# A change to a kernel

A Trainium2 kernel in raw Bass for eight cores. Each change is traced through the code before it is run; then its result is given, and at the end why.

## The inputs

From the reference program:

~~~python
D_MODEL = 1024
BATCH = 8
SEQ = 4096
DEPTH = 1
HEAD_DIM = 64
MIX_WIDTH = D_MODEL
ATT_WIDTH = MIX_WIDTH // 2
CONV_WIDTH = MIX_WIDTH - ATT_WIDTH
N_ATT_HEADS = ATT_WIDTH // HEAD_DIM
N_CONV_GROUPS = CONV_WIDTH // HEAD_DIM
N_GROUPS = N_ATT_HEADS + N_CONV_GROUPS
CONV_K = 3
D_FF = 256 * ((8 * D_MODEL // 3 + 255) // 256)
Q_BLOCK = 128
N_MOD = 9
EPS = 1e-6
IN_COLS = 3 * ATT_WIDTH + N_ATT_HEADS + 3 * CONV_WIDTH
def setup_inputs(seed: int = 0) -> dict:
    key = jax.random.key(seed)
    ks = jax.random.split(key, 20)
    f32 = jnp.float32
    D = D_MODEL
    def nrm(k, shape, fan_in):
        return jax.random.normal(k, shape, f32) * (fan_in ** -0.5)
    def gain(k, n):
        return 1.0 + 0.02 * jax.random.normal(k, (n,), f32)
    return {
        "x": jax.random.normal(ks[0], (BATCH, SEQ, D), f32),
        "c": jax.random.normal(ks[1], (BATCH, D), f32),
        "ada_w": nrm(ks[2], (D, N_MOD * D), D),
        "ada_b": 0.02 * jax.random.normal(ks[3], (N_MOD * D,), f32),
        "norm1_g": gain(ks[4], D),
        "ffn1_w_gate": nrm(ks[5], (D, D_FF), D),
        "ffn1_w_up": nrm(ks[6], (D, D_FF), D),
        "ffn1_w_down": nrm(ks[7], (D_FF, D), D_FF),
        "norm2_g": gain(ks[8], D),
        "w_in": nrm(ks[9], (D, IN_COLS), D),
        "forget_bias": 3.0 + 3.0 * jax.random.uniform(ks[10], (N_ATT_HEADS,), f32),
        "conv_w": nrm(ks[11], (CONV_K, CONV_WIDTH), CONV_K),
        "group_norm_g": gain(ks[12], MIX_WIDTH),
        "w_out": nrm(ks[13], (MIX_WIDTH, D), MIX_WIDTH),
        "norm3_g": gain(ks[14], D),
        "ffn2_w_gate": nrm(ks[15], (D, D_FF), D),
        "ffn2_w_up": nrm(ks[16], (D, D_FF), D),
        "ffn2_w_down": nrm(ks[17], (D_FF, D), D_FF),
        "final_g": gain(ks[18], D),
    }
~~~

## The kernel

This version passes the check below. Parts that the changes do not touch are left out, as marked.

~~~python
from contextlib import ExitStack
import numpy as np
import concourse.bass as bass
import concourse.mybir as mybir
from concourse.bass_utils import run_bass_kernel_spmd
F32 = mybir.dt.float32
BF16 = mybir.dt.bfloat16
AF = mybir.ActivationFunctionType
ALU = mybir.AluOpType
NB = 8
TB = 512
NFC = 22
# ... lines 13 to 20 left out
IN_UNITS = [(0, 256), (256, 256), (512, 256), (768, 256), (1024, 256), (1280, 264),
            (1544, 256), (1800, 256), (2056, 256), (2312, 256), (2568, 256), (2824, 256)]
IN_ORDER = (4, 5, 0, 1, 2, 3, 8, 10, 6, 9, 11, 7)
class Eng:
# ... lines 25 to 27 left out
    def wait_ge(self, sem, n):
        if n > self.seen.get(id(sem), 0):
            self.e.wait_ge(sem, n)
            self.seen[id(sem)] = n
# ... lines 32 to 44 left out
        before = self.until.get(b)
# ... lines 46 to 49 left out
    def tile(self, name):
        return self.banks[self.bank[name]]
WIDE = (0, 1, 2, 3, 4, 5, 6, 7)
FRING = (6, 7)
EARLY = 4
FRING4 = (2, 6, 3, 7)
def build_program():
    nc = bass.Bass("TRN2", target_bir_lowering=False)
    def din(name, shape):
# ... lines 59 to 65 stand in the diff
    w1u_d = din("w1u", [11, 128, 2048])
    w1d_d = din("w1d", [16, 128, 1536])
    win_d = din("win", [12, 128, 2112])
    wout_d = din("wout", [4, 128, 2048])
    w2g_d = din("w2g", [11, 128, 2048])
    w2u_d = din("w2u", [11, 128, 2048])
    w2d_d = din("w2d", [16, 128, 1536])
    out_d = nc.dram_tensor("outc", [NB, 128, 8 * TB], F32, kind="ExternalOutput")
# ... lines 74 to 82 left out
    hm_d = dscr("hms", [NB, 128, 8 * TB])
    with ExitStack() as st:
        base = [nc.sbuf_base + (-nc.sbuf_base) % 64]
        def at(name, off, shape, dt):
            return nc.alloc_sbuf_tensor_at(name, shape, dt, offset=off)
# ... lines 88 to 91 left out
        def sem(name):
            return st.enter_context(nc.semaphore(name))
# ... lines 94 to 96 left out
        KT = at("KT", o_arena, [128, 4, 8 * TB], BF16)
# ... lines 98 to 108 left out
        xb = [at(f"xb{k}", o_xb + 16384 * k, [128, 8, TB], F32) for k in range(2)]
        hT = at("hT", room(8192), [128, 8, TB], BF16)
        o_act = room(22528)
        actT = at("actT", o_act, [128, 12, TB], BF16)
        hF = at("hF", o_act + 12288, [128, 8, TB], BF16)
# ... lines 114 to 120 stand in the diff
        csb = at("csb", o_pt, [128, TB], F32)
        y1 = [at(f"y1{k}", o_pt + 2048 + 2048 * k, [128, TB], F32) for k in range(2)]
        o_osb = room(4096)
        osb = [at(f"osb{k}", o_osb + 2048 * k, [128, TB], F32) for k in range(2)]
        o_sq = room(4096)
        sq = [at(f"sq{k}", (o_sq if k < 4 else o_osb) + 1024 * (k % 4), [128, TB], BF16) for k in range(8)]
        nt = [at(f"nt{k}", room(2048), [128, TB], F32) for k in range(2)]
# ... lines 128 to 134 stand in the diff
        ident_b = at("ident_b", room(256), [128, 128], BF16)
        mean_b = at("mean_b", room(256), [128, 128], BF16)
        blk_b = at("blk_b", room(256), [128, 128], BF16)
# ... lines 138 to 142 left out
        scol = at("scol", room(32), [128, 8], F32)
# ... lines 144 to 156 left out
        sp_ = at("sp", room(128), [128, 4, 8], F32)
        hist = at("hist", room(32), [128, 4, 2], F32)
        assert base[0] <= nc.sbuf_usable_end, (base[0], nc.sbuf_usable_end)
        pbanks = [st.enter_context(nc.psum_tensor(f"pb{k}", [128, 512], F32)) for k in range(8)]
        d_w1 = [sem(f"d_w1{k}") for k in range(22)]
        d_wc1 = [sem(f"d_wc{k}") for k in range(NSLOT1)]
        d_ws1 = [sem(f"d_wsa{k}") for k in range(NSLOT1)]
        d_ws = [sem(f"d_wsb{k}") for k in range(NSLOT)]
# ... lines 165 to 173 stand in the diff
        d_hms = [sem(f"d_hms{k}") for k in range(8)]
        d_hm7 = sem("d_hm7")
        d_hml = sem("d_hml")
        d_out = [sem(f"d_out{k}") for k in range(2)]
        pe_done = sem("pe_done")
        p_const, p_ones = sem("p_const"), sem("p_ones")
        a_scol, a_sq, a_ln, a_rs = sem("a_scol"), sem("a_sq"), sem("a_ln"), sem("a_rs")
        a_h1, a_h2, a_h3 = sem("a_h1"), sem("a_h2"), sem("a_h3")
        a_silu, a_th, a_csb, a_bsb, a_y1 = sem("a_silu"), sem("a_th"), sem("a_csb"), sem("a_bsb"), sem("a_y1")
        a_gsq, a_gln, a_grs, a_q, a_v = sem("a_gsq"), sem("a_gln"), sem("a_grs"), sem("a_q"), sem("a_v")
        a_gcs, a_gcl, a_gcr = sem("a_gcs"), sem("a_gcl"), sem("a_gcr")
        a_ez, a_ez2, a_f, a_p = sem("a_ez"), sem("a_ez2"), sem("a_f"), sem("a_p")
        v_ada, v_modc, v_mods = sem("v_ada"), sem("v_modc"), sem("v_mods")
# ... lines 187 to 189 left out
        v_yT, v_k, v_z, v_v, v_cum, v_g = sem("v_yT"), sem("v_k"), sem("v_z"), sem("v_v"), sem("v_cum"), sem("v_g")
        v_bias, v_po, v_out, v_f, v_gsq = sem("v_bias"), sem("v_po"), sem("v_out"), sem("v_f"), sem("v_gsq")
        G = Banks(pbanks)
# ... lines 193 to 215 left out
        def ada_at(i, t):
            if i == 0:
                return range(32 + 16 * min(t, 11) // 11, 32 + 16 * min(t + 1, 11) // 11)
            if i == 1:
                return range(48 + 32 * t // NFC, 48 + 32 * (t + 1) // NFC)
            t += NFC * (i - 3)
            return range(80 + 64 * max(0, t) // 88, min(144, 80 + 64 * max(0, t + 1) // 88))
        def later(i, t, n):
            return (i + (t + n) // NFC, (t + n) % NFC)
        HALF_AT = {}
        LOAD_AT = {}
        for i_ in range(NB):
            for t_ in range(NFC):
# ... lines 229 to 236 stand in the diff
            norm_no[name] = m
            sq_before[name] = 8 * m
        def tensor_program(e):
            pe = Eng(e)
            def open_group(name, sem, n, bank=None):
                before = G.take(name, G.next(WIDE) if bank is None else bank, sem, n)
                if before is not None:
                    pe.wait_ge(before[0], before[1])
                return G.tile(name)
            def close_group(mm, name):
                mm.then_inc(pe_done, 1)
                G.close(name)
# ... lines 249 to 253 left out
            def unit_used(name, group):
                unit_end[unit_no[name]] = G.end[group]
            def mod_half(n):
                v, hc = n // 2, n % 2
                pe.wait_ge(v_ada, 8 * n + 8)
                ps = open_group(("mod", v, hc), v_modc, n + 1)
                for f in range(4):
                    mm = e.matmul(ps[:, f:f + 1], mod_acc[n % 2][:, f * 128:(f + 1) * 128], ones_f[:, 0:1],
                                  start=True, stop=True)
                close_group(mm, ("mod", v, hc))
            def norm_stats(kind, i):
                m = norm_no[(kind, i)]
                ps = open_group((kind, i), a_ln, m + 1)
                for dc in range(8):
                    pe.wait_ge(a_sq, sq_before[(kind, i)] + dc + 1)
                    mm = e.matmul(ps[:], mean_b[:], sq[dc][:], start=(dc == 0), stop=(dc == 7))
                close_group(mm, (kind, i))
            def ffn1(i):
                for h, (f0, nf) in enumerate(FH):
                    for fc in range(f0, f0 + nf):
                        n = NFC * i + fc
                        for kind, W, sem in (("g1", W1g, a_silu), ("u1", W1u, v_act)):
                            if i == 0 and fc % 2 == 0:
                                pe.wait_ge(d_w1[fc + (kind == "u1")], 16)
                            ps = open_group((kind, i, fc), sem, n + 1)
                            for kc in range(8):
                                pe.wait_ge(a_h1, 8 * i + kc + 1)
                                mm = e.matmul(ps[:], W[:, fc, kc, :], hT[:, kc, :], start=(kc == 0), stop=(kc == 7))
# ... lines 282 to 288 left out
                    for dc in range(8):
                        m = 16 * i + 8 * h + dc
                        ps = open_group(("d1", i, h, dc), v_dn1, m + 1)
# ... lines 292 to 296 left out
                        for j in range(nf):
                            pe.wait_ge(v_act, NFC * i + f0 + j + 1)
                            mm = e.matmul(ps[:], dv[:, j, :], actT[:, j, :], start=(j == 0), stop=(j == nf - 1))
# ... lines 300 to 306 stand in the diff
            def in_proj(i):
                if i > 0:
# ... lines 309 to 311 left out
                for tt in range(4):
                    n = 4 * i + tt
                    for what, wv, nw, sem in (("v0", v0v, 256, a_v), ("v1", v1v, 264, v_v)):
                        ps = open_group((what, i, tt), sem, n + 1)
                        for kc in range(8):
                            if i == 0:
                                pe.wait_ge(a_h1, 8 * NB + kc + 1)
                            mm = e.matmul(ps[:, 0:nw], hT[:, kc, tt * 128:(tt + 1) * 128], wv[:, kc, :],
# ... lines 320 to 323 left out
                for u in range(4):
                    wname = ("in", i, u)
                    wv = unit(wname)[:, 0:2048].rearrange("p (k f) -> p k f", k=8)
                    for s_ in range(2):
                        j = 2 * (u % 2) + s_
                        ps = open_group(("qk", i, u, s_), a_q if u < 2 else v_k, 4 * i + j + 1)
                        for kc in range(8):
                            mm = e.matmul(ps[:], wv[:, kc, s_ * 128:(s_ + 1) * 128], hT[:, kc, :],
# ... lines 332 to 339 left out
                    if u == 2:
# ... lines 341 to 343 left out
                        mm = e.matmul(ps[:, 32:64], ones_f[:], sp_[:].rearrange("p a h -> p (a h)"),
                                      start=True, stop=True)
                        close_group(mm, ("cum", i))
                for cc in range(4):
                    for what, u0, sem in (("C", 8, a_csb), ("X", 10, v_u), ("B", 6, a_bsb)):
                        wname = ("in", i, u0 + cc // 2)
                        wv = unit(wname)[:, 0:2048].rearrange("p (k f) -> p k f", k=8)
                        ps = open_group((what, i, cc), sem, 4 * i + cc + 1)
                        for kc in range(8):
                            mm = e.matmul(ps[:], wv[:, kc, (cc % 2) * 128:(cc % 2 + 1) * 128], hT[:, kc, :],
# ... lines 354 to 356 left out
            def ffn2(i, rings):
                for h, (f0, nf) in enumerate(FH):
                    for j in range(nf):
                        fc = f0 + j
                        n = NFC * i + fc
                        for kind, sem in (("g2", v_sg), ("u2", v_act2)):
                            wname = (kind, i, fc // 2)
                            wv = unit(wname)[:, 0:2048].rearrange("p (k f) -> p k f", k=8)
                            ps = open_group((kind, i, fc), sem, n + 1, G.next(rings[-1]))
                            for kc in range(8):
                                pe.wait_ge(a_h3, 8 * i + kc + 1)
                                mm = e.matmul(ps[:], wv[:, kc, (fc % 2) * 128:(fc % 2 + 1) * 128], hF[:, kc, :],
# ... lines 369 to 373 left out
                    for dc in range(8):
                        wname = ("d2", i, h, dc)
                        dv = unit(wname)[:, 0:nf * 128].rearrange("p (j d) -> p j d", j=nf)
                        ps = open_group(("d2", i, h, dc), v_dn2, 16 * i + 8 * h + dc + 1, G.next(rings[-1]))
                        for j in range(nf):
                            pe.wait_ge(v_act2, NFC * i + f0 + j + 1)
                            mm = e.matmul(ps[:], dv[:, j, :], actT[:, j, :], start=(j == 0), stop=(j == nf - 1))
                            if j == nf - 1:
                                close_group(mm, ("d2", i, h, dc))
                                unit_used(wname, ("d2", i, h, dc))
                            yield ("d2", i, h, dc) if j == nf - 1 else None
# ... lines 385 to 391 stand in the diff
                    while done[0] < upto:
                        name = next(fgen)
                        done[0] += 1
                        if name is not None:
                            closed.setdefault(key, []).append(name)
                def qk(s):
                    pr, kb = steps[s]
                    dq = kb - 4 * i
# ... lines 400 to 406 stand in the diff
                        ps = open_group(("s", i, s, half), a_p, 2 * (step0(i) + s) + half + 1, 2 * t + half)
                        both.append(ps)
                    for half in range(2):
                        b0 = 64 * half
                        mm = e.matmul(both[half][:, n0:TB], KT[b0:b0 + 64, pr, kb * 128:(kb + 1) * 128],
                                      qT[b0:b0 + 64, pr, n0:TB], start=True, stop=(dq < 0))
                        if dq < 0:
                            close_group(mm, ("s", i, s, half))
                    if dq >= 0:
                        for half in range(2):
                            mm = e.matmul(both[half][:, n0:n0 + 128], ident_b[:], mask_b[:], start=False, stop=True)
                            close_group(mm, ("s", i, s, half))
                def pv(s):
                    pr, kb = steps[s]
                    n0 = max(0, kb - 4 * i) * 128
                    for half in range(2):
# ... lines 423 to 431 left out
                        mm = e.matmul(po[:, n0:TB], Vc[:, kb, pr, c0:c0 + 128], pt[(2 * s + half) % 6][:, n0:TB],
                                      start=(kb == 0), stop=(kb == nkb - 1))
                        if kb == nkb - 1:
                            close_group(mm, ("po", i, pr, half))
                def gn_att(pr):
                    if i == 0:
# ... lines 438 to 444 stand in the diff
                    mm = e.matmul(ps[:], wb_b[:], osq[1][:], start=False, stop=True)
                    close_group(mm, ("ga", i, pr))
                total = 528 - TAIL if i > 0 else 0
                if i == NB - 1:
# ... lines 449 to 458 stand in the diff
                    if s >= nkb and s % nkb == 2:
                        gn_att(s // nkb - 1)
# ... lines 461 to 466 left out
                last = len(steps)
# ... lines 468 to 470 left out
                if i > 0:
                    fill(total + TAIL, (i, last))
# ... lines 473 to 494 stand in the diff
                in_proj(i)
                rest = attention(i)
                out_proj(i)
            for n, name in enumerate(rest):
                if name is not None:
                    closed.setdefault((NB, -1), []).append(name)
                if n == 9:
                    norm_stats("n3", NB - 1)
# ... lines 503 to 507 left out
            norm_stats("nf", NB - 1)
        def scalar_program(e):
            act = Eng(e)
            def group(name):
                act.wait_ge(pe_done, G.end[name])
                return G.tile(name)
            def square(kind, i, dc):
                name = (kind, i)
                if kind == "n1":
                    act.wait_ge(d_x[i % 2], 16 * (i // 2 + 1))
                    if i >= 3:
                        act.wait_ge(d_hms[dc], 16 * (i - 2))
                elif kind == "n2":
                    act.wait_ge(v_dn1, 16 * i + 8 + dc + 1)
                elif kind == "n3":
                    act.wait_ge(pe_done, G.end[("ga", i, 3)])
                    act.wait_ge(v_out, 8 * i + dc + 1)
                else:
                    act.wait_ge(pe_done, G.end[("ga", min(i + 1, NB - 1), 3)])
                    act.wait_ge(v_yT, 12 * min(i + 2, NB))
                    act.wait_ge(v_dn2, 16 * i + 8 + dc + 1)
                m = norm_no[name]
                if m > 0:
                    act.wait_ge(pe_done, G.end[NORMS[m - 1]])
                e.activation(sq[dc][:], xb[i % 2][:, dc, :], AF.Square).then_inc(a_sq, 1)
# ... lines 533 to 549 left out
            def h1(i):
                if i > 0:
                    act.wait_ge(pe_done, G.end[("u1", i - 1, NFC - 1)])
# ... lines 553 to 557 left out
            def h2(i, dc):
                n = 8 * (i - 1) + dc
                act.wait_ge(v_nm2, n + 1)
                if i < NB - 1:
                    dst = sq[dc][:]
                else:
# ... lines 564 to 573 stand in the diff
                    act.wait_ge(d_hm7, 16)
# ... lines 575 to 583 stand in the diff
                    ps = group(("g1", i, fc))
                    act.wait_ge(v_act, n - 2)
                    e.activation(sl[n % 3][:], ps[:], AF.Silu).then_inc(a_silu, 1)
# ... lines 587 to 589 left out
                        square("n2", i - 1, 2 * fc - 1)
                    if i > 1 and fc == 6:
                        rstd("n2", i - 1)
# ... lines 593 to 601 stand in the diff
                rstd("n1", i + 1)
                h1(i + 1)
            gcr = [nt[0], nt[1], rs[0], rs[1]]
            def gc_square(i, n):
                act.wait_ge(v_cv, 4 * i + n + 1)
                if n >= 2:
                    act.wait_ge(pe_done, G.end[("gc", i, n - 2)])
                e.activation(sq[n % 2][:], gsrc[n][:], AF.Square).then_inc(a_gcs, 1)
            def gc_ln(i, n0):
# ... lines 611 to 616 left out
                for n in range(n0, n0 + 2):
                    ps = group(("gc", i, n))
                    e.activation(gcr[n][:], ps[:], AF.Ln, bias=EPS, scale=1.0).then_inc(a_gcl, 1)
            def gc_exp(i, n0):
                for n in range(n0, n0 + 2):
                    act.wait_ge(a_gcl, 4 * i + n + 1)
                    e.activation(gcr[n][:], gcr[n][:], AF.Exp, scale=-0.5).then_inc(a_gcr, 1)
            def gn_ln(i, pr):
                k = 4 * i + pr
                ps = group(("ga", i, pr))
                act.wait_ge(v_yT, 12 * i + (4 + 2 * pr if pr > 0 else 0))
# ... lines 628 to 632 left out
            def in_proj(i):
# ... lines 634 to 659 left out
                for cc in range(4):
# ... lines 661 to 669 left out
                    act.wait_ge(v_yT, 12 * i)
# ... lines 671 to 684 left out
            def ga_square(i, pr):
# ... lines 686 to 688 left out
                if pr > 0:
                    act.wait_ge(pe_done, G.end[("ga", i, pr - 1)])
                else:
                    act.wait_ge(pe_done, G.end[("gc", i, 3)])
                e.activation(osq[0][0:65, :], osb[0][0:65, :], AF.Square).then_inc(a_gsq, 1)
                e.activation(osq[1][:], osb[1][:], AF.Square).then_inc(a_gsq, 1)
            def attention(i):
                steps = pair_steps(i)
                nkb = nkb_of(i)
                act.wait_ge(v_bias, i + 1)
                for s, (pr, kb) in enumerate(steps):
                    n0 = max(0, kb - 4 * i) * 128
# ... lines 701 to 744 left out
            e.activation(scol[:], ccol[:], AF.Silu).then_inc(a_scol, 1)
# ... lines 746 to 769 left out
        def vector_program(e):
            dve = Eng(e)
            def group(name):
# ... lines 773 to 796 stand in the diff
                ps = group(("mod", v, hc))
                c0 = v * 8 + 4 * hc
                e.tensor_tensor(modc[:, c0:c0 + 4], ps[:, 0:4], adabc[:, c0:c0 + 4], ALU.add).then_inc(v_modc, 1)
                if hc == 0:
# ... lines 801 to 814 left out
            def mod_derive(l):
                e.scalar_tensor_tensor(acol[:, l * 8:(l + 1) * 8], modc[:, (3 * l + 1) * 8:(3 * l + 2) * 8], 1.0,
                                       vecs[:, l * 8:(l + 1) * 8], ALU.add, ALU.mult).then_inc(v_mods, 1)
            def mod_gate(l):
                e.tensor_scalar(gcol[:, l * 8:(l + 1) * 8], modc[:, (3 * l + 2) * 8:(3 * l + 3) * 8],
                                (0.5, 1.0, 0.25)[l], None, ALU.mult).then_inc(v_mods, 1)
            def nm(kind, i, dc):
# ... lines 822 to 824 left out
                elif kind == "n2":
                    l, r, sem, h, n = 1, rs[1], v_nm2, a_h2, 8 * (i - 1) + dc
# ... lines 827 to 831 left out
                e.scalar_tensor_tensor(nt[dc % 2][:], xb[i % 2][:, dc, :], acol[:, l * 8 + dc:l * 8 + dc + 1],
                                       r[:], ALU.mult, ALU.mult).then_inc(sem, 1)
            def nt_free(kind, i):
                if kind == "n1":
                    dve.wait_ge(a_h1, 8 * i + 8)
                elif kind == "n2":
                    dve.wait_ge(a_h2, 8 * i)
# ... lines 839 to 845 left out
            def ffn1(i):
                for h, (f0, nf) in enumerate(FH):
                    if h == 1:
                        dve.wait_ge(pe_done, G.end[("d1", i, 0, 7)])
                    elif i > 0:
                        dve.wait_ge(pe_done, G.end[("d1", i - 1, 1, 7)])
                    for fc in range(f0, f0 + nf):
# ... lines 853 to 855 left out
                        e.tensor_tensor(actT[:, fc - f0, :], ps[:], sl[n % 3][:], ALU.mult).then_inc(v_act, 1)
# ... lines 857 to 871 left out
                    for dc in range(8):
# ... lines 873 to 875 left out
                        e.scalar_tensor_tensor(xb[i % 2][:, dc, :], ps[:], gcol[:, dc:dc + 1], xb[i % 2][:, dc, :],
                                               ALU.mult, ALU.add).then_inc(v_dn1, 1)
            gcr = [nt[0], nt[1], rs[0], rs[1]]
            def gc_scale(i, n):
                dve.wait_ge(a_gcr, 4 * i + n + 1)
                e.scalar_tensor_tensor(yT[:, 4 + n, :], gsrc[n][:], vecs[:, 36 + n:37 + n], gcr[n][:],
                                       ALU.mult, ALU.mult).then_inc(v_yT, 1)
            def final_scale(i, dc):
                dve.wait_ge(a_rs, norm_no[("nf", i)] + 1)
                e.scalar_tensor_tensor(xb[i % 2][:, dc, :], xb[i % 2][:, dc, :], vecs[:, 24 + dc:25 + dc],
                                       rs[1][:], ALU.mult, ALU.mult).then_inc(v_fx, 1)
# ... lines 887 to 1013 left out
            def attention(i):
                steps = pair_steps(i)
# ... lines 1016 to 1035 left out
            def out_proj(i):
# ... lines 1037 to 1039 left out
                for dc in range(8):
                    ps = group(("out", i, dc))
                    e.scalar_tensor_tensor(xb[i % 2][:, dc, :], ps[:], gcol[:, 8 + dc:9 + dc],
                                           xb[i % 2][:, dc, :], ALU.mult, ALU.add).then_inc(v_out, 1)
# ... lines 1044 to 1066 left out
            dve.wait_ge(v_yT, 12 * NB)
# ... lines 1068 to 1078 left out
        def sync_program(e):
            sp = Eng(e)
            def converted(source):
                c = conv_no[source]
                sp.wait_ge(d_conv[c % 8], 16 * (c // 8 + 1))
            def load_d1(i, h):
                nf = FH[h][1]
                for dc in range(8):
                    m = 16 * i + 8 * h + dc
                    sp.wait_ge(pe_done, G.end[("d1", (m - 8) // 16, (m - 8) // 8 % 2, dc)])
                    sp.wait_ge(d_s1s[dc], 16 * (h + 1))
                    e.dma_start(out=wd1[dc][:, 0:nf * 128],
                                in_=s1d[h * 8 + dc][:, 0:nf * 128]).then_inc(d_ws1[dc], 16)
            def keep_d1(h):
                nf = FH[h][1]
                for dc in range(8):
                    sp.wait_ge(d_wc1[dc], 16 * (h + 1))
                    e.dma_start(out=s1d[h * 8 + dc][:, 0:nf * 128],
                                in_=wd1[dc][:, 0:nf * 128]).then_inc(d_s1s[dc], 16)
            def load(name, src, ncol, source):
                n = unit_no[name]
                if n >= NSLOT:
                    sp.wait_ge(pe_done, unit_end[n - NSLOT])
                elif n < 4:
                    sp.wait_ge(pe_done, G.end[("d1", NB - 1, 1, min(4, (4224 * (n + 1) - 1) // 3072))])
                else:
                    sp.wait_ge(v_modc, 18)
# ... lines 1106 to 1120 stand in the diff
                if i >= 3:
                    sp.wait_ge(v_nm2, 8 * (i - 2))
                src = x_d[i] if i < NB else x1_d[0]
                e.dma_start(out=xb[i % 2][:].rearrange("p a t -> p (a t)"), in_=src).then_inc(d_x[i % 2], 16)
            def store_x1(i):
                sp.wait_ge(v_dn1, 16 * i + 16)
                e.dma_start(out=x1_d[i], in_=xb[i % 2][:].rearrange("p a t -> p (a t)")).then_inc(d_x1s[i % 2], 16)
            e.dma_start(out=vecs[:], in_=vecs_d.ap()).then_inc(d_vecs, 16)
            e.dma_start(out=ccol[:], in_=ccol_d.ap()).then_inc(d_ccol, 16)
            e.dma_start(out=adabc[:], in_=adabc_d.ap()).then_inc(d_adab, 16)
# ... lines 1131 to 1138 stand in the diff
                store_x1(i - 1)
                load_d1(i, 0)
                load_x(i + 1)
                load_d1(i, 1)
            for name in sorted(unit_no, key=unit_no.get):
# ... lines 1144 to 1157 left out
        def gpsimd_program(e):
            gp = Eng(e)
            count = [0]
            def const(op):
                op.then_inc(p_const, 1)
                count[0] += 1
                gp.wait_ge(p_const, count[0])
            def load_w1(u):
                src = w1g_d if u % 2 == 0 else w1u_d
                W = W1g if u % 2 == 0 else W1u
                k = u // 2
                e.dma_start(out=W[:, 2 * k:2 * k + 2, :, :].rearrange("p a k f -> p (a k f)"),
# ... lines 1170 to 1177 stand in the diff
            const(e.memset(ident_b[:], 0.0))
            const(e.affine_select(ident_b[:], ident_b[:], [[-1, 128]], ALU.not_equal, 1.0,
                                  base=0, channel_multiplier=1))
# ... lines 1181 to 1196 left out
            def cast_d1(h):
                nf = FH[h][1]
                for dc in range(8):
                    if h == 1:
                        gp.wait_ge(pe_done, G.end[("d1", 0, 0, dc)])
                        gp.wait_ge(d_s1s[dc], 16)
                    elif dc >= 5:
                        gp.wait_ge(v_ada, 32)
                    e.dma_start(out=wd1[dc][:, 0:nf * 128],
                                in_=w1d_d[h * 8 + dc][:, 0:nf * 128]).then_inc(d_wc1[dc], 16)
            def conv(name, out_ap, in_ap):
                c = conv_no[name] = len(conv_no)
                if c >= 8:
                    gp.wait_ge(d_conv[c % 8], 16 * (c // 8))
                e.dma_start(out=out_ap, in_=in_ap).then_inc(d_conv[c % 8], 16)
            todo = [(("in", u), sin[u][:, 0:8 * IN_UNITS[u][1]], win_d[u][:, 0:8 * IN_UNITS[u][1]]) for u in IN_ORDER]
            todo += [(("o", u), sout[u], wout_d[u]) for u in range(4)]
            for h, (f0, nf) in enumerate(FH):
                for u in range(f0 // 2, (f0 + nf) // 2):
# ... lines 1216 to 1231 stand in the diff
                gp.wait_ge(pe_done, G.end[("B", i - 1, 3)])
                if i < NB - 1:
                    for dc in range(8):
                        gp.wait_ge(d_hms[dc], 16 * i)
                else:
                    gp.wait_ge(d_hm7, 16)
                e.dma_start(out=hT[:].rearrange("p a t -> p (a t)"), in_=hm_d[i]).then_inc(d_hml, 16)
            def load_x1(i):
                if i == 1:
                    gp.wait_ge(d_x1s[1], 16 * (NB // 2))
                    gp.wait_ge(v_nm2, 8 * (NB - 1))
                else:
                    gp.wait_ge(d_out[i % 2], 16 * (i // 2))
                e.dma_start(out=xb[i % 2][:].rearrange("p a t -> p (a t)"), in_=x1_d[i]).then_inc(d_x1l[i % 2], 16)
            def store_out(i):
                gp.wait_ge(v_fx, 8 * i + 8)
                e.dma_start(out=out_d[i], in_=xb[i % 2][:].rearrange("p a t -> p (a t)")).then_inc(d_out[i % 2], 16)
            gp.wait_ge(a_h2, 8 * (NB - 1))
            e.dma_start(out=hm_d[NB - 1], in_=h7[:].rearrange("p a t -> p (a t)")).then_inc(d_hm7, 16)
# ... lines 1251 to 1258 left out
            for dc in range(8):
                gp.wait_ge(v_fx, 8 * (NB - 1) + dc + 1)
                e.dma_start(out=out_d[NB - 1][:, dc * TB:(dc + 1) * TB], in_=xb[(NB - 1) % 2][:, dc, :]).then_inc(d_out[1], 16)
            gp.wait_ge(d_out[0], 16 * (NB // 2))
            gp.wait_ge(d_out[1], 16 * (NB // 2 - 1 + 8))
# ... lines 1264 to 1280 left out
        for dc in range(8):
# ... lines 1282 to 1284 left out
def kernel(x, c, ada_w, ada_b, norm1_g, ffn1_w_gate, ffn1_w_up, ffn1_w_down,
# ... lines 1286 to 1299 left out
    vecs[:, 52:60] = np.broadcast_to(f32(forget_bias)[None, :], (128, 8))
    win = np.zeros((12, 128, 2112), np.float32)
# ... lines 1302 to 1308 stand in the diff
        "w2g": np.stack([_units(f32(ffn2_w_gate), u * 256, 256) for u in range(11)]),
        "w2u": np.stack([_units(f32(ffn2_w_up), u * 256, 256) for u in range(11)]),
# ... lines 1311 to 1313 left out
    for b in range(8):
        m = dict(shared)
        m["xc"] = np.ascontiguousarray(x[b].reshape(8, 512, 8, 128).transpose(0, 3, 2, 1).reshape(8, 128, 4096))
# ... lines 1317 to 1324 left out
~~~

## The check

Each version is built for the chip and then run in the instruction-level simulator with its race detector on. The run must end, and the outputs must be finite and agree with the reference within bounds. A version can fail by a data race, a semaphore race, a deadlock, NaN or inf, wrong values, a read of memory that it has not written, or a refusal by the build. The simulator fills memory that was never written with NaN and refuses most reads of bytes that still belong to an earlier tile.

## Change 1, to the kernel above

~~~diff
--- before.py
+++ after.py
@@ -59,7 +59,7 @@
         return nc.dram_tensor(name, shape, F32, kind="ExternalInput")
     x_d = din("xc", [NB, 128, 8 * TB])
     ccol_d = din("ccol", [128, 8])
-    ada_d = din("ada", [9, 2, 8, 128, 512])
+    ada_d = din("ada", [9, 2, 4, 128, 1024])
     vecs_d = din("vecs", [128, 60])
     adabc_d = din("adabc", [128, 72])
     w1g_d = din("w1g", [11, 128, 2048])
@@ -114,7 +114,7 @@
         gnr = at("gnr", o_act + 20480, [128, TB], F32)
         h7 = at("h7", o_act, [128, 8, TB], BF16)
         wd1 += [at(f"wd1{5 + k}", o_act + 12288 + 3072 * k, [128, 1536], BF16) for k in range(3)]
-        ada_early = [at(f"ada_early{k}", o_act + 2048 * k, [128, 512], F32) for k in range(10)]
+        ada_early = [at(f"ada_early{k}", o_act + 4096 * k, [128, 1024], F32) for k in range(5)]
         o_pt = room(6144)
         pt = [at(f"pt{k}", o_pt + 1024 * k, [128, TB], BF16) for k in range(6)]
         sl = [at(f"sl{k}", o_pt + 3072 + 1024 * k, [128, TB], BF16) for k in range(3)]
@@ -128,7 +128,7 @@
         osq = [at(f"osq{k}", o_sq + 1024 * k, [128, TB], BF16) for k in range(2)]
         o_gsrc = room(8192)
         gsrc = [at(f"gsrc{k}", o_gsrc + 2048 * k, [128, TB], F32) for k in range(4)]
-        ada_late = [at(f"ada_late{k}", o_gsrc + 2048 * k, [128, 512], F32) for k in range(4)]
+        ada_late = [at(f"ada_late{k}", o_gsrc + 4096 * k, [128, 1024], F32) for k in range(2)]
         rs = [at(f"rs{k}", room(2048), [128, TB], F32) for k in range(2)]
         ones_f = at("ones_f", room(512), [128, 128], F32)
         tri_f = at("tri_f", room(512), [128, 128], F32)
@@ -165,9 +165,9 @@
         d_s1s = [sem(f"d_s1s{k}") for k in range(NSLOT1)]
         d_conv = [sem(f"d_conv{k}") for k in range(8)]
         d_vecs, d_ccol, d_adab = sem("d_vecs"), sem("d_ccol"), sem("d_adab")
-        d_ada = [sem(f"d_ada{k}") for k in range(10)]
-        d_adl = [sem(f"d_adl{k}") for k in range(4)]
-        d_adg = [sem(f"d_adg{k}") for k in range(4)]
+        d_ada = [sem(f"d_ada{k}") for k in range(5)]
+        d_adl = [sem(f"d_adl{k}") for k in range(2)]
+        d_adg = [sem(f"d_adg{k}") for k in range(2)]
         d_x = [sem(f"d_x{k}") for k in range(2)]
         d_x1s = [sem(f"d_x1s{k}") for k in range(2)]
         d_x1l = [sem(f"d_x1l{k}") for k in range(2)]
@@ -229,8 +229,11 @@
                 for k_ in ada_at(i_, t_):
                     if k_ % 8 == 7:
                         HALF_AT[later(i_, t_, 2 if i_ > 0 else 1)] = k_ // 8
-                    if 48 <= k_ + 4 < 144:
-                        LOAD_AT.setdefault(later(i_, t_, 1), []).append(k_ + 4)
+                    if k_ % 2 == 1 and 24 <= k_ // 2 + 2 < 72:
+                        LOAD_AT.setdefault(later(i_, t_, 1), []).append(k_ // 2 + 2)
+        KORDER = (4, 5, 6, 7, 0, 1, 2, 3)
+        YT_AT = [6, 8, 10, 12, 1, 2, 3, 4]
+        NLATE = 7
         NORMS = norms_in_order()
         sq_before = {}
         for m, name in enumerate(NORMS):
@@ -300,7 +303,7 @@
                         close_group(mm, ("d1", i, h, dc))
             def gn_conv(i, n):
                 pe.wait_ge(a_gcs, 4 * i + n + 1)
-                ps = open_group(("gc", i, n), a_gcl, 4 * i + n + 1, n % 2 if i <= EARLY else 2 * (n % 2))
+                ps = open_group(("gc", i, n), a_gcl, 4 * i + n + 1, n % 2 if 1 <= i <= EARLY else 2 * (n % 2))
                 mm = e.matmul(ps[:], blk_b[:], sq[n % 2][:], start=True, stop=True)
                 close_group(mm, ("gc", i, n))
             tile_no = [0]
@@ -385,7 +388,7 @@
             def attention(i):
                 steps = pair_steps(i)
                 nkb = nkb_of(i)
-                rings = [FRING4 if i <= EARLY else FRING]
+                rings = [FRING4 if 1 <= i <= EARLY else FRING]
                 fgen = ffn2(i - 1, rings) if i > 0 else iter(())
                 done = [0]
                 def fill(upto, key):
@@ -400,7 +403,7 @@
                     n0 = max(0, dq) * 128
                     pe.wait_ge(a_q, 4 * i + pr + 1)
                     pe.wait_ge(v_k, 4 * (kb // 4) + pr + 1)
-                    t = tile_no[0] % 2 if i > EARLY else 0
+                    t = 0 if 1 <= i <= EARLY else tile_no[0] % 2
                     tile_no[0] += 1
                     both = []
                     for half in range(2):
@@ -438,7 +441,7 @@
                         pe.wait_ge(v_gsq, 2 * pr + 2)
                     else:
                         pe.wait_ge(a_gsq, 8 * (i - 1) + 2 * pr + 2)
-                    t = tile_no[0] % 2 if i > EARLY else 0
+                    t = 0 if 1 <= i <= EARLY else tile_no[0] % 2
                     tile_no[0] += 1
                     ps = open_group(("ga", i, pr), a_gln, 4 * i + pr + 1, 2 * t)
                     e.matmul(ps[:], wa_b[0:65, :], osq[0][0:65, :], start=True, stop=False)
@@ -449,10 +452,10 @@
                     total = 528 - TAIL - REST
                 qk(0)
                 for s in range(len(steps)):
-                    if s + 1 < len(steps) and i > EARLY:
+                    if s + 1 < len(steps) and not 1 <= i <= EARLY:
                         qk(s + 1)
                     fill(total * (2 * s + 1) // (2 * len(steps)), (i, s))
-                    if s + 1 < len(steps) and i <= EARLY:
+                    if s + 1 < len(steps) and 1 <= i <= EARLY:
                         qk(s + 1)
                     pv(s)
                     fill(total * (2 * s + 2) // (2 * len(steps)), (i, s))
@@ -473,22 +476,31 @@
                 rings.append(WIDE)
                 return fgen
             def out_proj(i):
-                for dc in range(8):
+                def part(dc, n0, n1):
                     wname = ("o", i, dc // 2)
                     wv = unit(wname)[:, 0:2048].rearrange("p (k f) -> p k f", k=8)
-                    ps = open_group(("out", i, dc), v_out, 8 * i + dc + 1)
-                    for n_, kc in enumerate((4, 5, 6, 7, 0, 1, 2, 3)):
-                        pe.wait_ge(v_yT, 12 * i + (kc - 3 if kc >= 4 else 4 + 2 * kc + 2))
+                    if n0 == 0:
+                        open_group(("out", i, dc), v_out, 8 * i + dc + 1)
+                    ps = G.tile(("out", i, dc))
+                    for n_ in range(n0, n1):
+                        kc = KORDER[n_]
+                        pe.wait_ge(v_yT, 12 * i + YT_AT[kc])
                         mm = e.matmul(ps[:], wv[:, kc, (dc % 2) * 128:(dc % 2 + 1) * 128], yT[:, kc, :],
                                       start=(n_ == 0), stop=(n_ == 7))
-                    close_group(mm, ("out", i, dc))
-                    unit_used(wname, ("out", i, dc))
+                    if n1 == 8:
+                        close_group(mm, ("out", i, dc))
+                        unit_used(wname, ("out", i, dc))
+                for dc in range(8):
+                    if dc == 0:
+                        for d in range(4):
+                            part(d, 0, NLATE)
+                    part(dc, NLATE if dc < 4 else 0, 8)
                     if dc == 2 and 0 < i < NB - 1:
                         norm_stats("nf", i - 1)
             pe.wait_ge(p_const, N_CONST)
+            norm_stats("n1", 0)
             for n in range(4):
                 mod_half(n)
-            norm_stats("n1", 0)
             for i in range(NB):
                 ffn1(i)
             for i in range(NB):
@@ -564,10 +576,6 @@
                     dst = h7[:, dc, :]
                 e.activation(dst, nt[dc % 2][:], AF.Identity, bias=modc[:, 24 + dc:25 + dc],
                              scale=1.0).then_inc(a_h2, 1)
-            def store_h2(i, dc):
-                n = 8 * (i - 1) + dc
-                act.wait_ge(a_h2, n + 1)
-                e.dma_start(out=hm_d[i][:, dc * TB:(dc + 1) * TB], in_=sq[dc][:]).then_inc(d_hms[dc], 16)
             def h3(i, dc):
                 act.wait_ge(v_nm3, 8 * i + dc + 1)
                 if i == 0 and dc == 0:
@@ -575,9 +583,9 @@
                 e.activation(hF[:, dc, :], nt[dc % 2][:], AF.Identity, bias=modc[:, 48 + dc:49 + dc],
                              scale=1.0).then_inc(a_h3, 1)
             def load_rows(i, t):
-                for k in LOAD_AT.get((i, t), ()):
-                    act.wait_ge(v_ada, k - 3)
-                    e.dma_start(out=ada_late[k % 4][:], in_=ada_d[k // 16, k // 8 % 2, k % 8]).then_inc(d_adg[k % 4], 16)
+                for p in LOAD_AT.get((i, t), ()):
+                    act.wait_ge(v_ada, 2 * p - 2)
+                    e.dma_start(out=ada_late[p % 2][:], in_=ada_d[p // 8, p // 4 % 2, p % 4]).then_inc(d_adg[p % 2], 16)
             def ffn1(i):
                 for fc in range(NFC):
                     n = NFC * i + fc
@@ -593,9 +601,6 @@
                     if i > 1 and 7 <= fc <= 10:
                         h2(i - 1, 2 * fc - 14)
                         h2(i - 1, 2 * fc - 13)
-                    if i > 1 and 8 <= fc <= 11:
-                        store_h2(i - 1, 2 * fc - 16)
-                        store_h2(i - 1, 2 * fc - 15)
                     if 16 <= fc <= 19:
                         square("n1", i + 1, 2 * fc - 32)
                         square("n1", i + 1, 2 * fc - 31)
@@ -773,24 +778,24 @@
                 dve.wait_ge(pe_done, G.end[name])
                 return G.tile(name)
             def ada_row(k):
-                n, kc = k // 8, k % 8
+                n, kc, p = k // 8, k % 8, k // 2
                 acc = mod_acc[n % 2]
-                if k < 32:
-                    dve.wait_ge(d_ada[k % 10], 16 * (k // 10 + 1))
-                    aw = ada_early[k % 10]
+                if p < 16:
+                    dve.wait_ge(d_ada[p % 5], 16 * (p // 5 + 1))
+                    aw = ada_early[p % 5][:, 512 * (k % 2):512 * (k % 2) + 512]
                 else:
-                    if k < 48:
-                        dve.wait_ge(d_adl[k % 4], 16 * (k // 4 - 7))
+                    if p < 24:
+                        dve.wait_ge(d_adl[p % 2], 16 * (p // 2 - 7))
                     else:
-                        dve.wait_ge(d_adg[k % 4], 16 * (k // 4 - 11))
-                    aw = ada_late[k % 4]
+                        dve.wait_ge(d_adg[p % 2], 16 * (p // 2 - 11))
+                    aw = ada_late[p % 2][:, 512 * (k % 2):512 * (k % 2) + 512]
                 if kc == 0:
                     if n >= 2:
                         dve.wait_ge(pe_done, G.end[("mod", (n - 2) // 2, n % 2)])
-                    e.tensor_scalar(acc[:], aw[:], scol[:, kc:kc + 1], None, ALU.mult).then_inc(v_ada, 1)
+                    e.tensor_scalar(acc[:], aw, scol[:, kc:kc + 1], None, ALU.mult).then_inc(v_ada, 1)
                 else:
                     dve.wait_ge(v_ada, k)
-                    e.scalar_tensor_tensor(acc[:], aw[:], scol[:, kc:kc + 1], acc[:],
+                    e.scalar_tensor_tensor(acc[:], aw, scol[:, kc:kc + 1], acc[:],
                                            ALU.mult, ALU.add).then_inc(v_ada, 1)
             def mod_half(n):
                 v, hc = n // 2, n % 2
@@ -1106,15 +1111,14 @@
                 converted(source)
                 e.dma_start(out=wsl[n % NSLOT][:, 0:ncol], in_=src).then_inc(d_ws[n % NSLOT], 16)
             def load_ada(v):
-                for k in range(16 * v, 16 * v + 16):
+                for p in range(8 * v, 8 * v + 8):
                     if v < 2:
-                        if k >= 10:
-                            sp.wait_ge(v_ada, k - 9)
-                        e.dma_start(out=ada_early[k % 10][:], in_=ada_d[v, k // 8 % 2, k % 8]).then_inc(d_ada[k % 10], 16)
+                        if p >= 5:
+                            sp.wait_ge(v_ada, 2 * p - 8)
+                        e.dma_start(out=ada_early[p % 5][:], in_=ada_d[v, p // 4 % 2, p % 4]).then_inc(d_ada[p % 5], 16)
                     else:
-                        if k >= 36:
-                            sp.wait_ge(v_ada, k - 3)
-                        e.dma_start(out=ada_late[k % 4][:], in_=ada_d[v, k // 8 % 2, k % 8]).then_inc(d_adl[k % 4], 16)
+                        sp.wait_ge(v_ada, max(32, 2 * p - 2))
+                        e.dma_start(out=ada_late[p % 2][:], in_=ada_d[v, p // 4 % 2, p % 4]).then_inc(d_adl[p % 2], 16)
             def load_x(i):
                 if i >= 2:
                     sp.wait_ge(d_x1s[i % 2], 16 * (i // 2))
@@ -1131,8 +1135,8 @@
             load_x(0)
             load_ada(0)
             load_ada(1)
+            load_ada(2)
             load_x(1)
-            load_ada(2)
             keep_d1(0)
             keep_d1(1)
             for i in range(1, NB):
@@ -1170,8 +1174,6 @@
                             in_=src[k]).then_inc(d_w1[u], 16)
             const(e.memset(ones_f[:], 1.0))
             const(e.memset(mean_b[:], 1.0 / 1024.0))
-            load_w1(0)
-            load_w1(1)
             const(e.memset(tri_f[:], 1.0))
             const(e.affine_select(tri_f[:], tri_f[:], [[1, 128]], ALU.is_ge, 0.0,
                                   base=0, channel_multiplier=-1))
@@ -1216,16 +1218,26 @@
                     todo += [(("g2", u), s2g[u], w2g_d[u]), (("u2", u), s2u[u], w2u_d[u])]
                 for k in range(8 * h, 8 * h + 8):
                     todo.append((("d2", k), s2d[k][:, 0:nf * 128], w2d_d[k][:, 0:nf * 128]))
-            for u in range(2, 12):
+            gp.wait_ge(v_ada, 28)
+            for u in range(12):
                 load_w1(u)
             cast_d1(0)
             for u in range(12, 22):
                 load_w1(u)
             cast_d1(1)
+            def store_h2(i):
+                for dc in range(8):
+                    gp.wait_ge(a_h2, 8 * (i - 1) + dc + 1)
+                    e.dma_start(out=hm_d[i][:, dc * TB:(dc + 1) * TB], in_=sq[dc][:]).then_inc(d_hms[dc], 16)
+            stored = 1
             for c, (name, out_ap, in_ap) in enumerate(todo):
-                t = 3 * NFC + 86 * c // len(todo)
+                t = 2 * NFC + 128 * c // len(todo)
+                while stored < NB - 1 and t >= NFC * (stored + 1) + 9:
+                    store_h2(stored)
+                    stored += 1
                 gp.wait_ge(pe_done, G.end[("u1", t // NFC, t % NFC)])
                 conv(name, out_ap, in_ap)
+            assert stored == NB - 1
             gp.wait_ge(pe_done, G.end[("u1", NB - 1, NFC - 1)])
             e.memset(Vc[:, :, :, 64:66], 1.0).then_inc(p_ones, 1)
             def load_h(i):
@@ -1302,7 +1314,8 @@
     for u, (c0, ncol) in enumerate(IN_UNITS):
         win[u, :, 0:8 * ncol] = _units(f32(w_in), c0, ncol)
     shared = {
-        "ada": np.ascontiguousarray(f32(ada_w).reshape(8, 128, 9, 2, 512).transpose(2, 3, 0, 1, 4)),
+        "ada": np.ascontiguousarray(f32(ada_w).reshape(4, 2, 128, 9, 2, 512)
+                                    .transpose(3, 4, 0, 2, 1, 5).reshape(9, 2, 4, 128, 1024)),
         "adabc": _col(ada_b), "vecs": vecs,
         "w1g": _ffn_resident(f32(ffn1_w_gate)), "w1u": _ffn_resident(f32(ffn1_w_up)), "w1d": _down(f32(ffn1_w_down)),
         "win": win, "wout": np.stack([_units(f32(w_out), u * 256, 256) for u in range(4)]),
~~~

### Trace

1. Hunks in order.
- `ada_d` becomes [9,2,4,128,1024]; `ada_early` becomes 5 x 4096 B, `ada_late` 2 x 4096 B; `d_ada`, `d_adl`, `d_adg` shrink to 5, 2, 2.
- `LOAD_AT` holds pair numbers; `KORDER`, `YT_AT`, `NLATE` are new.
- `gn_conv`, `rings`, `qk`, `gn_att` and the step loop treat i = 0 like i > `EARLY` (PSUM banks 0 to 3).
- `out_proj` opens four groups before finishing the first; `norm_stats("n1", 0)` precedes the four `mod_half` calls.
- `store_h2` leaves the scalar queue for gpsimd, among conversions that start at tile 44.
- `load_rows`, `ada_row`, `load_ada` use pairs; `load_ada(2)` precedes `load_x(1)`.
- W1 loads wait for `v_ada` 28.
- The host packing of `ada` changes.

2. Bytes. Early: 5 x 4096 = 20480, as 10 x 2048 was, ending where `gnr` starts. Late: 2 x 4096 = 8192 = `room(8192)`. No SBUF growth. A [128,1024] fp32 row fills 4096 B exactly.

3. Packing. Row d = 256a + 128h + part. The reshape (4,2,128,9,2,512) with transpose (3,4,0,2,1,5) gives (v, hc, a, part, h, col). `ada_row(k)` takes p = k//2 and half k%2, so kc = 2(p%4) + k%2. Since p//4 = k//8 = n, the index `[p // 8, p // 4 % 2, p % 4]` names the right block. For k = 13: n = 1, kc = 5, p = 6, a = 2, h = 1, which is 2·2+1 = 5. Values agree.

4. Early ring. p = 5 overwrites slot 0 after `2 * p - 8` = 2, when rows 0 and 1 are consumed. p = 15 waits 22, rows 20 and 21 of p = 10. DVE waits 16·(p//5+1): p = 15 asks 64, its fourth load. Each semaphore has one DMA in flight, because the next is issued only after DVE consumed the previous one; the Trainium skill's DMA page warns about exactly the opposite case.

5. Late ring. p = 16 and 17 wait 32; p = 18 waits 34; p = 23 waits 44. `d_adl` targets: p = 16 gives 16, p = 22 gives 64. `d_adg`: p = 24 gives 16, p = 71 gives 16·24 = 384, the 24th odd pair. p = 24 is loaded after v_ada 46, so p = 22 (rows 44, 45) is finished with.

6. Can a row be wanted before its load is issued? Odd row k at tile t triggers pair k//2+2, whose first row is k+3, at tile t+1. At i = 1 the rate is 32/22, at most two rows a tile, so row k+3 falls at t+1 at the earliest. Trips: k = 49 at t = 1 loads p = 26 at t = 2, and row 52 is at t = 3. k = 51 at t = 2 loads p = 27 at t = 3, and row 54 is at t = 4. For i >= 3 the rate is 64/88 and the distance grows. The load's wait, 2p-2 = k+1, is already met by DVE's earlier tile. k = 45 in i = 0 starts p = 24. No cycle appears in the printed lines.

7. SP order. `load_ada(2)` needs up to v_ada 44, which is row 43. In i = 0 row 43 comes at t = 8, in the first half of `ffn1(0)`. Does that half need `load_x(1)` or `keep_d1`? It needs `hT`, W1 from gpsimd and silu. `xb[1]` is first read by `square("n1", 1)` at fc = 16, so `load_x(1)` comes in time. `keep_d1(0)` is wanted by `cast_d1(1)`, for the second half. Closed.

8. Gpsimd start. `gp.wait_ge(v_ada, 28)` needs rows 0 to 27. Row 24 (n = 3) waits for `mod` (0,1), so PE must get through `norm_stats("n1", 0)` and `mod_half(1)`. That norm needs `mean_b` (a constant issued before the wait), squares of `xb[0]`, and `load_x(0)`, which SP issues before ada. No W1 is involved. Where ACT issues those first squares is left out (lines 746 to 769). Their printed waits name only `d_x`, so nothing shown asks for a mod result. Constants no longer have W1 loads among them, which only reorders that queue.

9. `store_h2` on gpsimd. 54 todo items: t runs from 44 to 44 + 128·53//54 = 169. `stored` = 1 triggers at t >= 53, 6 at t >= 163, so the assertion for 7 holds. Deadlock question: `square("n1", 3)` at fc 16 of `ffn1(2)` (tile 60) waits d_hms 16. The items before the store have t <= 52, needing u1 (2,8) at most, which lies ahead of that square. The store itself waits for h2 at fc 7 to 10. Then it issues. The last, at t >= 163, has predecessors t <= 162, u1 (7,8); `square("n1", 8)` is at fc 16 of `ffn1(7)`. No cycle.

10. Is `sq[dc]` safe while the store reads it? h2(i) writes it at `ffn1(i+1)`; the next writer is `square("n1", i+2)`, waiting d_hms[dc] 16·i, the i-th store. For i = 6 it is n1(8), value 96. The write-to-read order is `a_h2` 8(i-1)+dc+1, on the producing activation. Successive increments of one `d_hms` are separated by that ACT wait followed by the next h2. `load_h` targets are untouched, and hm 7 still uses `d_hm7`.

11. `out_proj`. `YT_AT` = 6, 8, 10, 12 for kc 0 to 3 and 1 to 4 for kc 4 to 7 equals the old expression. Seven chunks (4,5,6,7,0,1,2) run for d = 0 to 3, then kc 3 finishes each with stop. `start` is on n_ = 0 alone. Four groups stay open in four banks; the Trainium skill's PSUM page makes first_mm clear only its own bank and quadrants, so open groups in distinct banks do not disturb each other. `G.next(WIDE)` is left out; over eight banks, a rotating choice uses four, and a fifth for `nf` at dc = 2 while dc 3 is open. Releases needed by those opens are of already closed groups. Closes run dc 0, 1, 2, matching `v_out`'s order, and `unit_used` ends on the later dc of each pair.

12. Attention 0. There is no fill (`iter(())`), so FRING is unused. Tiles alternate banks 0,1 and 2,3: `qk(1)` uses 2,3 before `pv(0)`, and `qk(2)` waits for `a_p` of step 0. The `pt` ring of 6 covers three steps. `gn_att(0)` at s = 6 is tile 8, bank 0, formerly step 6, whose `a_p` `pv(6)` already needed. Next, `qk(8)` is tile 9, banks 2,3, waiting for step 7's exponentials; presumably ACT has `ga` closed by then. Each open waits on the bank's last occupant, so no PSUM conflict follows. ACT's interleaving and the `gn_conv` call place are left out, but the pattern is the one used for i > `EARLY`, with nkb = 4 the only difference.

13. Weighing. No counted value disagrees. The riskiest access is the gpsimd read of `sq[dc]`, closed by `act.wait_ge(d_hms[dc], 16 * (i - 2))`. What remains is a possible cycle in the unseen ACT order in attention 0 or in `Banks.next`. The forecast is a pass, with deadlock as the next likeliest.

Verdict before the run: it passes the check (chance of passing: 80 in 100).

### Result

The version passed the check. It also gave the right result on a Trainium2 chip.

## Why change 1 passed

A near version read memory that it had not written, or went out of bounds:

~~~text
RuntimeError: Attempt to read data for sbuf tensor sq40_96 (id: 59) accessed memory that's potentially conflicting with
  - sq0_98 (line 87, 
~~~

From that version to this one:

~~~diff
--- before.py
+++ after.py
@@ -124,5 +124,4 @@
         osb = [at(f"osb{k}", o_osb + 2048 * k, [128, TB], F32) for k in range(2)]
         o_sq = room(4096)
-        sq4 = [at(f"sq4{k}", (o_sq, o_osb)[k], [128, 4 * TB], BF16) for k in range(2)]
         sq = [at(f"sq{k}", (o_sq if k < 4 else o_osb) + 1024 * (k % 4), [128, TB], BF16) for k in range(8)]
         nt = [at(f"nt{k}", room(2048), [128, TB], F32) for k in range(2)]
@@ -173,5 +172,5 @@
         d_x1s = [sem(f"d_x1s{k}") for k in range(2)]
         d_x1l = [sem(f"d_x1l{k}") for k in range(2)]
-        d_hms = [sem(f"d_hms{k}") for k in range(2)]
+        d_hms = [sem(f"d_hms{k}") for k in range(8)]
         d_hm7 = sem("d_hm7")
         d_hml = sem("d_hml")
@@ -530,5 +529,5 @@
                     act.wait_ge(d_x[i % 2], 16 * (i // 2 + 1))
                     if i >= 3:
-                        act.wait_ge(d_hms[dc // 4], 16 * (i - 2))
+                        act.wait_ge(d_hms[dc], 16 * (i - 2))
                 elif kind == "n2":
                     act.wait_ge(v_dn1, 16 * i + 8 + dc + 1)
@@ -1227,13 +1226,13 @@
                 load_w1(u)
             cast_d1(1)
-            def store_h2(i, hc):
-                gp.wait_ge(a_h2, 8 * (i - 1) + 4 * hc + 4)
-                e.dma_start(out=hm_d[i][:, 4 * hc * TB:4 * (hc + 1) * TB], in_=sq4[hc][:]).then_inc(d_hms[hc], 16)
+            def store_h2(i):
+                for dc in range(8):
+                    gp.wait_ge(a_h2, 8 * (i - 1) + dc + 1)
+                    e.dma_start(out=hm_d[i][:, dc * TB:(dc + 1) * TB], in_=sq[dc][:]).then_inc(d_hms[dc], 16)
             stored = 1
             for c, (name, out_ap, in_ap) in enumerate(todo):
                 t = 2 * NFC + 128 * c // len(todo)
                 while stored < NB - 1 and t >= NFC * (stored + 1) + 9:
-                    store_h2(stored, 0)
-                    store_h2(stored, 1)
+                    store_h2(stored)
                     stored += 1
                 gp.wait_ge(pe_done, G.end[("u1", t // NFC, t % NFC)])
@@ -1245,6 +1244,6 @@
                 gp.wait_ge(pe_done, G.end[("B", i - 1, 3)])
                 if i < NB - 1:
-                    for hc in range(2):
-                        gp.wait_ge(d_hms[hc], 16 * i)
+                    for dc in range(8):
+                        gp.wait_ge(d_hms[dc], 16 * i)
                 else:
                     gp.wait_ge(d_hm7, 16)
~~~

The weakest place is the store of the h2 rows, moved from the scalar queue to gpsimd. The activation writes `sq[dc]`. `gp.wait_ge(a_h2, 8 * (i - 1) + dc + 1)` is met by that activation's own increment, and the DMA reads `in_=sq[dc][:]`, the same tensor. The next writer, `square("n1", i + 2)`, is held by `act.wait_ge(d_hms[dc], 16 * (i - 2))`, a count the store's completion supplies.

The near version waited for the last of four rows and then read `in_=sq4[hc][:]`. `sq4[0]` is [128, 2048] BF16 at `o_sq`, 4096 bytes, lying exactly over `sq[0]` to `sq[3]`. Nothing printed writes under the name sq4, so the bytes still belonged to the `sq` tiles. The message names this pair: a read of sq40 conflicting with sq0.

The rule comes from the check's statement and the message: most reads of bytes that still belong to another tile are refused, this one among them. It is an ownership rule by tensor; the ordering in the near version was already by semaphore. On a chip the alias would address the same bytes, so that version would likely store the right rows (not run).

The trace in hindsight. Step 10 decided it: it pairs the store's `a_h2` wait with the next writer's `d_hms` wait, but never asks under which tensor name the DMA reads, which is what the near version got wrong.

Step 12 is false in "with nkb = 4 the only difference": at i = 0 `fgen` is also `iter(())`, `total` is 0, and `gn_att` waits for `v_gsq` instead of `a_gsq`. The same step had itself said that no fill runs.

Steps 8, 11 and 12 rested on left-out lines: the first squares, `Banks.next`, and the scalar engine's order in attention. "ACT has `ga` closed by then" was a guess, and a wrong one: `qk(8)` waits only for step 7's exponentials, and ACT reads `ga` after them. The pass settles, for the simulator, the doubt about a cycle there.

To carry over. When a DMA that reads an SBUF tile is moved to another queue or merged with its neighbours, check that it reads through the tensor that was written, since most reads through an alias while the bytes still belong to the tile that was written are refused by the simulator, and that a next writer which is a compute instruction, as the square is here, is ordered after the DMA's completion.
